# A change to a kernel

A Trainium2 kernel in raw Bass. Each change is traced through the code before it is run; then its result is given, and at the end why.

## The inputs

From the reference program:

~~~python
D_MODEL = 2048
BATCH = 1
SEQ = 512
DEPTH = 1
DEC_BATCH = 8
DEC_SEQ = 1
PAST_LEN = 2048
PAGE_SIZE = 128
WINDOWS = (128, 512, 2048)
DILATIONS = (1, 4, 16)
N_GROUPS = 3
A_HEADS = 8
A_HEAD_DIM = 128
A_QKV = N_GROUPS * A_HEADS * A_HEAD_DIM
A_WIDTH = A_HEADS * A_HEAD_DIM
R_HEADS = 8
R_KEY_DIM = 256
R_VAL_DIM = 256
R_QK = R_HEADS * R_KEY_DIM
R_WIDTH = R_HEADS * R_VAL_DIM
R_CHUNK = 128
PLE_DIM = 256
EPS = 1e-6
SPLITS = (A_QKV, A_QKV, A_QKV, A_WIDTH, R_QK, R_QK, R_WIDTH, R_WIDTH, D_MODEL, D_MODEL)
N_IN = 3 * A_QKV + A_WIDTH + 2 * R_QK + 2 * R_WIDTH + 2 * D_MODEL
kernel_name = 'hybrid_dilated_attn_retention_step'
_drawn_inputs = setup_inputs
def setup_inputs(seed: int = 0) -> dict:
    key = jax.random.key(seed)
    ks = jax.random.split(key, 20)
    f32 = jnp.float32
    def nrm(k, shape, scale):
        return scale * jax.random.normal(k, shape, f32)
    def win_shape(w):
        return (DEPTH, DEC_BATCH, min(w, PAST_LEN), 2, A_HEADS, A_HEAD_DIM)
    return {
        'x_prompt': nrm(ks[0], (BATCH, SEQ, D_MODEL), 1.0),
        'x_sample': nrm(ks[1], (DEC_BATCH, DEC_SEQ, D_MODEL), 1.0),
        'cache_win0': nrm(ks[2], win_shape(WINDOWS[0]), 1.0),
        'cache_win1': nrm(ks[3], win_shape(WINDOWS[1]), 1.0),
        'cache_win2': nrm(ks[4], win_shape(WINDOWS[2]), 1.0),
        'state_ret': nrm(ks[5], (DEPTH, DEC_BATCH, R_HEADS, R_KEY_DIM, R_VAL_DIM), 0.25),
        'p_prompt': nrm(ks[6], (DEPTH, BATCH, SEQ, PLE_DIM), 1.0),
        'p_sample': nrm(ks[7], (DEPTH, DEC_BATCH, DEC_SEQ, PLE_DIM), 1.0),
        'g_pre': 1.0 + nrm(ks[8], (DEPTH, D_MODEL), 0.02),
        'w_in': nrm(ks[9], (DEPTH, D_MODEL, N_IN), D_MODEL ** -0.5),
        'g_ret': 1.0 + nrm(ks[10], (DEPTH, R_WIDTH), 0.02),
        'w_a_out': nrm(ks[11], (DEPTH, A_WIDTH, D_MODEL), A_WIDTH ** -0.5),
        'w_r_out': nrm(ks[12], (DEPTH, R_WIDTH, D_MODEL), R_WIDTH ** -0.5),
        'w_o': nrm(ks[13], (DEPTH, D_MODEL, D_MODEL), D_MODEL ** -0.5),
        'g_post': 1.0 + nrm(ks[14], (DEPTH, D_MODEL), 0.02),
        'w_ple_gate': nrm(ks[15], (DEPTH, D_MODEL, D_MODEL), D_MODEL ** -0.5),
        'w_ple_proj': nrm(ks[16], (DEPTH, PLE_DIM, D_MODEL), PLE_DIM ** -0.5),
    }
def setup_inputs(seed=0):
    import zlib
    import numpy as np
    out = dict(_drawn_inputs(seed))
    spreads = {}
    factors = {}
    for name, (base, spread) in spreads.items():
        noise = np.random.default_rng([zlib.crc32(name.encode()), seed]).standard_normal(out[name].shape)
        drawn = base * np.exp(spread * noise) if base else spread * noise
        out[name] = __import__('jax').numpy.asarray(drawn.astype(out[name].dtype))
    for name, factor in factors.items():
        out[name] = (out[name] * factor).astype(out[name].dtype)
    return out
~~~

## The kernel

This version passes the check below. Parts that the changes do not touch are left out, as marked.

~~~python
from contextlib import ExitStack
import numpy as np
import concourse.bass as bass
from concourse import mybir
from concourse.alu_op_type import AluOpType as ALU
F32 = mybir.dt.float32
F32R = mybir.dt.float32r
ACT = mybir.ActivationFunctionType
AX = mybir.AxisListType
P = 128
D = 2048
KD = D // P
T = 512
TB = T // P
NS = 8
TC = T + NS
HC = TC // 2
H = 8
# ... lines 19 to 24 left out
RK = 256
# ... lines 26 to 43 left out
    def due(self, s, skip=0):
        self.n[id(s)] = self.n.get(id(s), 0) + 1 + skip
        return self.units.get(id(s), 1) * self.n[id(s)]
# ... lines 47 to 54 left out
class FillsRead:
    def __init__(self, fills):
        self.fills, self.n = fills, {}
# ... lines 58 to 67 stand in the diff
       "A1": [("raw", c, m) for m in range(2) for c in (2, 3)]}
AHEAD = 6
class Pair:
# ... lines 71 to 76 stand in the diff
          c_ident, c_dist, c_slope, c_decay, c_kdec, c_bias, c_gamma, c_move,
          y_prompt, y_sample, win0p, win1p, win2p, ret_p, win0s, win1s, win2s, ret_s):
# ... lines 79 to 87 left out
    def sem(name):
        return stack.enter_context(nc.semaphore(name))
    def att_pairs(h):
        q, k, v = ([base + g * 1024 + h * P for g in range(G)] for base in (QA, KA, VA))
        return [(q[0], q[1]), (k[0], k[1]), (q[2], k[2]), (v[0], v[1]), (v[2], ZA + h * P)]
    pairs = []
# ... lines 94 to 100 stand in the diff
            add_pair("F" if h == 0 and j < 2 else "S", w_in, cols)
    for h in range(H):
        for base in (QR, KR, VR, ZR):
            add_pair("S", w_in, (base + h * RK, base + h * RK + P))
    for i in range(KD // 2):
# ... lines 106 to 117 stand in the diff
    WR, WO, PL = WA + KD // 2, WA + KD, WA + KD + KD // 2
    WG = PL + 1
    N_ALL = pairs[-1].first + pairs[-1].n
    op_of = {p.first + n: (p, n) for p in pairs for n in range(p.n)}
    U = stack.enter_context(nc.sbuf_tensor("moving", [P, 2, KD, TC], F32R))
    W = stack.enter_context(nc.sbuf_tensor("weights", [P, AHEAD, 2, 4, P], F32R))
    raw = stack.enter_context(nc.sbuf_tensor("raw_weights", [P, 2, 8, 2, P], F32))
# ... lines 125 to 129 left out
    over_zs = nc.sbuf_tensor("turned_input", [P, 2, 2, TC], F32R)
# ... lines 131 to 134 left out
    POOL_F = 15824
    pool_f = stack.enter_context(nc.sbuf_tensor("stage_buffers", [P, POOL_F], F32))
# ... lines 137 to 142 left out
    V = stack.enter_context(nc.sbuf_tensor("combined_moving", [P, 2, 3, 4, HC], F32R))
    tmp_w = stack.enter_context(nc.sbuf_tensor("combined_weights", [P, 4, P], F32))
    part = stack.enter_context(nc.sbuf_tensor("partial_sums", [P, 3, HC], F32))
    acc = stack.enter_context(nc.psum_tensor("acc", [P, 2, 2, 512], F32))
# ... lines 147 to 185 left out
    k_rows, k_q = t(NS, HD), t(NS, HD)
# ... lines 187 to 192 stand in the diff
    sm = [t(T - P * j) for j in range(TB)]
# ... lines 194 to 209 left out
    M, X = t(KD, TC), t(8, TC)
    sg_in, tmp = t(2, TC), t(TC)
# ... lines 212 to 215 left out
    sqb, sqsum, nrs = sg_in, tmp, sg_in[:, 0, :]
# ... lines 217 to 226 left out
    s_wload = sems("weights_loaded", 2)
    s_sum = sem("weight_sums_ready")
    s_whi = sem("weights_hi")
    s_wready = sem("weights_ready")
    s_used = sem("weights_used")
    s_accfree = sems("acc_free", 2)
# ... lines 233 to 237 left out
    s_sq = sem("squares_ready")
# ... lines 239 to 242 left out
    s_uhi = sem("moving_hi")
    s_mov = sem("moving_ready")
    s_block = sem("moving_blocks_combined")
    s_vhi = sem("combined_hi")
    s_comb = sem("combined_ready")
# ... lines 248 to 313 left out
    s_tile = sems("tile_loaded_in_slot_", 8)
# ... lines 315 to 320 stand in the diff
    s_h = sem("h_ready")
# ... lines 322 to 339 left out
    def raw_chunk(c, m):
        return raw[:, c // 2, 4 * (c % 2):4 * (c % 2) + 4, m, :]
# ... lines 342 to 356 left out
    loads_due, read_until, at = {}, {}, [0, 0]
    last_read = [-1, -1]
    for p in pairs:
        for half in halves_of(p):
# ... lines 361 to 376 left out
    N_COPIES = NS * (16 + 4 + 1)
# ... lines 378 to 383 stand in the diff
    @block.sync
    def _(sp):
# ... lines 386 to 391 left out
        def load(p, half):
            if read_until[p.nth, half] >= 0:
                sp.wait_ge(s_wready, read_until[p.nth, half] + 1)
            if p.mode == "P":
                for k in range(2):
                    rows = w_proj[0][k * P:(k + 1) * P, half * 8 * P:(half + 1) * 8 * P]
                    sp.dma_start(raw[:, half, :, k, :], rows.rearrange("p (n c) -> p n c", c=P)).then_inc(s_wload[half], 16)
# ... lines 399 to 401 left out
            if adjacent(p):
                sp.dma_start(raw[:, half].rearrange("p k m c -> p k (m c)"), rows[:, :, p.cols[0]:p.cols[0] + 2 * P]
                             ).then_inc(s_wload[half], 16)
            else:
                for m in range(2):
                    sp.dma_start(raw[:, half, :, m, :], rows[:, :, p.cols[m]:p.cols[m] + P]).then_inc(s_wload[half], 16)
# ... lines 408 to 436 left out
    def _(pe):
        count = Count(UNITS)
        halfcols = [(0, HC), (HC, TC)]
        passes = [(0, 0), (0, 1), (1, 0)]
        def moving(first, half):
            a, b = halfcols[half]
            return lambda up, kk: U[:, up, first + kk, a:b]
        def combined(n):
            return lambda up, kk: V[:, up, n, kk, :]
        def product(g, m, half, mov, start, stop):
            for kk in range(4):
                for n, (wp, up) in enumerate(passes):
                    mm = pe.matmul(acc[:, m, half, 0:HC], W[:, g % AHEAD, wp, kk, :], mov(up, kk),
                                   start=(start and kk == 0 and n == 0), stop=(stop and kk == 3 and n == 2),
                                   skip_group_check=True)
            return mm
        def both_halves(g, m, first, start, stop, tiles_due=None):
            for kk in range(4):
                if tiles_due:
                    pe.wait_ge(s_mov, tiles_due[first + kk])
# ... lines 457 to 462 left out
        def acc_ready(m):
            pe.wait_ge(s_accfree[m], count.due(s_accfree[m]))
        def strassen_pair(p, hooks):
            g = p.first
            for n in range(p.n):
# ... lines 468 to 492 stand in the diff
                    if n == 7:
                        pe.wait_ge(s_read, 3 * p.sums + 3)
                    mm = product(g + n, m, 1, moving(4 * k, 1), False, k == 1)
                mm.then_inc(s_used, 1)
        def plain_pair(p, hooks, due=None):
            g, seen, first_of = p.first, {}, [True, True]
            left = [sum(o[2] == m for o in OPS[p.mode]) for m in range(2)]
            for n, (_, c, m) in enumerate(OPS[p.mode]):
                for f in hooks.get(n, ()):
                    f()
                pe.wait_ge(s_wready, g + n + 1)
                if first_of[m]:
                    acc_ready(m)
                left[m] -= 1
                tile = 4 * c if p.w is not w_a else 8 + 4 * (c % 2)
                mm = both_halves(g + n, m, tile, first_of[m], left[m] == 0, None if c in seen else due)
                first_of[m], seen[c] = False, True
                mm.then_inc(s_used, 1)
# ... lines 511 to 549 left out
        def scores_near(half):
# ... lines 551 to 553 left out
            for b in (2 * half, 2 * half + 1):
                k0, k1 = max(b - 1, 0) * P, (b + 1) * P
# ... lines 556 to 603 left out
        attention_tail = {0: [lambda: prob_turn(2)], 1: [lambda: prob_turn(3)], 2: [lambda: head_rows(vT[:, 0, :], 0)],
# ... lines 605 to 726 left out
        for i in range(KD):
# ... lines 728 to 732 left out
            if i == 4:
# ... lines 734 to 742 stand in the diff
                pe.wait_ge(s_free[2 + j], count.due(s_free[2 + j]))
# ... lines 744 to 752 left out
        def square_means():
# ... lines 754 to 756 left out
            pe.matmul(aux[:, 0, 0:HC], mean_d[:], sqsum[:, 0:HC], start=True, stop=True)
# ... lines 758 to 765 stand in the diff
                square_means()
            pe.wait_ge(s_wready, pairs[PL].first + n + 1)
            acc_ready(n % 2)
            for k in range(2):
                for m, (wp, up) in enumerate(passes):
# ... lines 771 to 773 left out
            mm.then_inc(s_used, 1)
# ... lines 775 to 793 left out
                fills.add(f"sample out {n // 4}", n // 4)
# ... lines 795 to 800 stand in the diff
            if g >= AHEAD:
                act.wait_ge(s_used, g - AHEAD + 1)
            half = half_of(g)
# ... lines 804 to 811 stand in the diff
        act.sem_inc(s_accfree[1], 1)
# ... lines 813 to 815 left out
        junk = U[:, 1, 12:16, 0:T]
        for tb in range(TB):
# ... lines 818 to 821 left out
            for q in range(4):
                if q % 2 == 0:
                    act.wait_ge(s_full[q], filled.due(f"x{q}"))
                    act.activation(xT[:, 4 * q:4 * q + 4, tb * P:(tb + 1) * P],
                                   aux[:, q, :].rearrange("p (n c) -> p n c", n=4), ACT.Copy).then_inc(s_free[q], 1)
# ... lines 827 to 831 left out
        act.activation(row_r, row_ms, ACT.Sqrt, scale=1.0 / D, bias=eps[:, 0:1])
        act.drain().then_inc(s_rowsq, 1)
        act.wait_ge(s_full[0], filled.due("xs"))
        act.activation(xT[:, :, T:TC], aux[:, 0, 0:P].rearrange("p (n c) -> p n c", n=KD), ACT.Copy).then_inc(s_free[0], 1)
# ... lines 836 to 838 left out
        act.wait_ge(s_xt, count.due(s_xt, skip=1))
        act.wait_ge(s_full[0], filled.due("rstd"))
        act.activation(rstd[:, 0:T], aux[:, 0, :], ACT.Copy).then_inc(s_free[0], 1)
        act.activation(rstd[:, T:TC], aux[:, 1, 0:NS], ACT.Copy).then_inc(s_free[1], 1)
        act.drain().then_inc(s_std, 1)
        for n in range(KD):
            act.wait_ge(s_u, count.due(s_u))
            act.activation(U[:, 0, FIRST_KS[n], :], utmp[:, n % 4, :], ACT.Copy).then_inc(s_uhi, 1)
# ... lines 847 to 849 left out
            return zs[:, tile * NS:(tile + 1) * NS]
# ... lines 851 to 861 stand in the diff
                if n >= split:
                    hi(g + n + AHEAD)
        def scale_of(p):
            return RK ** -0.5 if RET <= p.nth < GATE and (p.nth - RET) % 4 == 1 else 1.0
        def rows_copy(dst, ready, free):
            act.wait_ge(s_full[3], filled.due("head rows"))
            act.wait_ge(free, count.due(free))
            act.activation(dst, aux[:, 3, :].rearrange("p (t c) -> p t c", t=TB), ACT.Copy).then_inc(s_free[3], 1)
# ... lines 870 to 884 left out
        def prob_copy(m):
# ... lines 886 to 891 left out
            act.activation(dst, aux[:, bank, 0:dst.shape[-1]], ACT.Copy).then_inc(s_free[bank], 1)
# ... lines 893 to 897 left out
        def keep_columns(h):
            act.wait_ge(s_zT, 9 * (h + 1))
            act.activation(zs[:, 0:9 * H * NS].rearrange("p (n h b) -> p n h b", n=9, h=H)[:, :, h:h + 1, :],
                           zh.rearrange("p (n o b) -> p n o b", n=9, o=1), ACT.Copy)
            act.drain().then_inc(s_zcopy, 1)
# ... lines 903 to 918 stand in the diff
                {1: [lambda: rows_copy(v_nat[:, 0], s_vnat, s_vfree[0])], 4: [gap_exps],
                 5: [lambda: rows_copy(v_nat[:, 1], s_vnat, s_vfree[1])], 10: [lambda: prob_copy(0), lambda: prob_copy(1)]},
            ]
            for j in range(5):
                steps(pairs[ATT + 5 * h + j], hooks[j], 0 if h or j else 4)
        def scaled_states(slot, h):
            act.wait_ge(s_rst[slot], count.due(s_rst[slot], skip=2 * QB - 1))
            a = r_st[:, slot].rearrange("p b j e -> p (b j e)")
            act.activation(a, a, ACT.Copy, scale=gam[:, h:h + 1]).then_inc(s_rgam, 1)
# ... lines 928 to 937 left out
        def ret_v_rows(e):
            act.wait_ge(s_full[e], filled.due("v rows"))
            act.activation(vn[:, :, e * P:(e + 1) * P], aux[:, e, :].rearrange("p (t c) -> p t c", t=TB),
                           ACT.Copy).then_inc(s_free[e], 1)
            act.drain().then_inc(s_vn, 1)
        def ret_squares(e):
            act.wait_ge(s_full[2 + e], filled.due(f"ret values {e}"))
            act.activation(rsq[:, e, :], aux[:, 2 + e, :], ACT.Square).then_inc(s_sq, 1)
# ... lines 946 to 1007 left out
        def ret_tiles(i):
            if i == 0:
                act.wait_ge(s_ysmp, 1)
                act.wait_ge(s_used, pairs[WA].first)
                sampled_tiles(ysmp_ret[:, 0:8], 0)
            act.wait_ge(s_tile[i], 16)
            y_tile(i, i)
        def last_ret_tiles():
            act.wait_ge(s_used, pairs[WR].first)
# ... lines 1017 to 1020 left out
        for i in range(KD // 2):
# ... lines 1022 to 1041 stand in the diff
            act.drain().then_inc(s_sq, 1)
        def turned_input():
            for j in range(2):
                act.wait_ge(s_full[2 + j], filled.due(f"p{j}"))
                act.activation(pT[0][:, j, 0:T], aux[:, 2 + j, :], ACT.Copy).then_inc(s_phi, 1)
            act.wait_ge(s_full[1], filled.due("ps"))
            act.activation(pT[0][:, :, T:TC], aux[:, 1, 0:2 * NS].rearrange("p (n c) -> p n c", n=2), ACT.Copy).then_inc(s_phi, 1)
        def projected_out(n):
            act.wait_ge(s_used, pairs[PL].first + n + 1)
            act.activation(halves(projected[n]), acc[:, n % 2, :, 0:HC], ACT.Copy).then_inc(s_accfree[n % 2], 1)
        def norm_std():
# ... lines 1053 to 1056 left out
            act.activation(nrs[:, 0:HC], aux[:, 0, 0:HC], ACT.Sqrt, bias=eps[:, 0:1]).then_inc(s_free[0], 1)
            act.activation(nrs[:, HC:TC], aux[:, 1, 0:HC], ACT.Sqrt, bias=eps[:, 0:1]).then_inc(s_free[1], 1)
            act.drain().then_inc(s_std, 1)
        def h_tile(n):
# ... lines 1061 to 1070 stand in the diff
            projected_out(n)
            hi(pairs[PL].first + n + AHEAD)
# ... lines 1073 to 1078 left out
        def ple_out(slot):
            act.wait_ge(s_full[slot], filled.due(f"out {slot}"))
            act.wait_ge(s_ofree[slot], count.due(s_ofree[slot]))
            act.activation(onat[:, slot, :], aux[:, slot, :], ACT.Copy).then_inc(s_free[slot], 1)
            act.drain().then_inc(s_onat, 1)
        def ple_gate(p, j):
            act.wait_ge(s_used, p.first + (4 * (j + 1) if p.mode == "N" else 7 + j))
            if p.nth > WG or j:
                act.wait_ge(s_out, 2 * (p.nth - WG) + j)
            act.activation(halves(sgt), acc[:, j, :, 0:HC], ACT.Sigmoid).then_inc(s_accfree[j], 1)
# ... lines 1089 to 1101 left out
    def _(dve):
        count, filled = Count(UNITS), FillsRead(fills)
        def lo(g):
# ... lines 1105 to 1127 stand in the diff
        dve.sem_inc(s_svfree, 1)
        dve.sem_inc(s_rhalf, 2)
        dve.memset(small[:, 184:256], 0.0)
        dve.sem_inc(s_sqadd, 2)
# ... lines 1132 to 1165 left out
        for m in range(KD + 2):
# ... lines 1167 to 1173 left out
            if n >= 0:
# ... lines 1175 to 1177 left out
                dve.tensor_tensor(U[:, 1, k, :], utmp[:, n % 4, :], U[:, 0, k, :].bitcast(F32),
                                  ALU.subtract).then_inc(s_mov, 1)
                if n in (9, 11, 13, 15):
                    lo(AHEAD + (n - 9) // 2)
        def put(out, bank, other_part, scale, order):
            if order:
                bank, other_part = by_residue(bank), None if other_part is None else by_residue(other_part)
            if other_part is None:
                return dve.tensor_copy(out, bank)
            return dve.scalar_tensor_tensor(out=out, in0=bank, scalar=scale, in1=other_part, op0=ALU.mult, op1=ALU.add)
        PARTS = {(0, 0): 2, (0, 1): 0, (1, 0): 1, (1, 1): 2}
# ... lines 1189 to 1195 stand in the diff
                return
            n = HC - NS
            if order:
                a = put(in_residue_order(dst[:, 0:T])[:, HC // RES:P], bank[:, 0:n],
                        None if more is None else more[:, 0:n], scale, True)
            else:
                a = put(dst[:, HC:TC], bank, more, scale, False)
            if sampled is not None:
                b = put(sampled, bank[:, n:HC], None if more is None else more[:, n:HC], scale, False)
                b.then_inc(s_accfree[m], 1)
            else:
                a.then_inc(s_accfree[m], 1)
            dve.drain().then_inc(ready, 1)
# ... lines 1209 to 1225 stand in the diff
                            evict(p, m, half, tiles[m])
                for f in hooks.get(n, ()):
                    f()
                if n >= split:
# ... lines 1230 to 1254 stand in the diff
            bank = g - 1
# ... lines 1256 to 1319 left out
        def rows_keep():
# ... lines 1321 to 1324 left out
        def sample_keys(g, h):
            dve.wait_ge(s_sk, count.due(s_sk, skip=1))
            dve.tensor_tensor(k_rows, k_rows, k_q, ALU.mult)
            dve.drain()
            at = h * NS + g * NR
            dve.tensor_reduce(scol[:, at:at + NS], k_rows, AX.X, ALU.add).then_inc(s_skfree, 1)
        def attention_output():
# ... lines 1332 to 1337 left out
            return zh[:, n * NS:(n + 1) * NS]
# ... lines 1339 to 1346 stand in the diff
                {3: [gaps], 4: [shares, normed]},
            ]
            tiles = [
# ... lines 1350 to 1494 left out
        def ret_head(h):
# ... lines 1496 to 1507 left out
            for j in range(4):
                steps(pairs[RET + 4 * h + j], kinds[j],
                      merged(j, hooks[j], state_hooks(h - 1) if h else {}, value_hooks(h - 2) if h >= 2 else {}),
                      scale=RK ** -0.5 if j == 1 else 1.0)
# ... lines 1512 to 1530 left out
        def y_tile(slot, n):
            dve.wait_ge(s_uhi, count.due(s_uhi))
            dve.tensor_tensor(U[:, 1, n, 0:T], X[:, slot, 0:T], U[:, 0, n, 0:T].bitcast(F32), ALU.subtract).then_inc(s_mov, 1)
# ... lines 1534 to 1536 left out
        def attention_tiles(n0):
# ... lines 1538 to 1541 left out
            if n0:
                dve.drain().then_inc(s_yinfree, 1)
        for i in range(KD):
# ... lines 1545 to 1557 left out
            mine[7] = [*mine.get(7, []), buffer_free]
# ... lines 1559 to 1564 stand in the diff
            dve.tensor_tensor(halves(M[:, 2 * i + j, :]), acc[:, j, :, 0:HC], halves(sg_in[:, j, :]), ALU.mult
                              ).then_inc(s_accfree[j], 1)
        def ret_tiles(i):
            if i == 0:
# ... lines 1569 to 1580 stand in the diff
            dve.drain()
            dve.tensor_tensor(halves(tmp), acc[:, j, :, 0:HC], halves(sg_in[:, j, :]), ALU.mult).then_inc(s_accfree[j], 1)
            dve.drain()
            mt = M[:, 2 * i + j, :]
            dve.tensor_tensor(mt, mt, tmp, ALU.add)
            dve.drain().then_inc(s_m, 1)
        def moving_lo(n, src):
# ... lines 1588 to 1601 stand in the diff
        def add_squares(i, j):
            dve.drain()
            dve.wait_ge(s_sq, count.due(s_sq))
            dve.tensor_tensor(sqsum, sqsum, sqb[:, j, :], ALU.add).then_inc(s_sqadd, 1)
            if i == KD // 2 - 1 and j == 1:
                dve.drain().then_inc(s_sqsum, 1)
        def turned_input():
            for j in range(2):
                dve.wait_ge(s_phi, j + 1)
                dve.tensor_tensor(pT[1][:, j, 0:T], aux[:, 2 + j, :], pT[0][:, j, 0:T].bitcast(F32),
                                  ALU.subtract).then_inc(s_free[2 + j], 1)
                dve.drain().then_inc(s_plo, 1)
            dve.wait_ge(s_phi, 3)
# ... lines 1615 to 1625 stand in the diff
        g = pairs[PL].first + AHEAD
# ... lines 1627 to 1642 left out
        def ple_unit(i, j):
# ... lines 1644 to 1648 left out
            dve.tensor_tensor(outT[:, j, :], etmp, M[:, 2 * i + j, :], ALU.add).then_inc(s_out, 1)
# ... lines 1650 to 1656 left out
    def _(pool):
        count = Count(UNITS)
# ... lines 1659 to 1801 left out
        def gate_loads(which, i):
            q = (WA, WR)[which] + i
            for j in range(2):
                pool.wait_ge(s_accfree[j], 1 + q)
                pool.dma_start(sg_in[:, j, :], sg_scr[which, 2 * i + j]).then_inc(s_sgin[j], 16)
        gate_loads(0, 0)
        pool.wait_ge(s_yinfree, 1)
# ... lines 1809 to 1816 left out
        for kv in range(2):
            for g in range(G):
                at = ((1 + kv) * G + g) * NS
                pool.dma_start(wins[g][0, :, WIN[g] - 1, kv],
# ... lines 1821 to 1827 stand in the diff
            pool.wait_ge(s_tile[n % 8], 16 * (3 + n // 8))
            pool.wait_ge(s_mr, count.due(s_mr))
            pool.tensor_tensor(M[:, n, :], X[:, n % 8, :], M[:, n, :], ALU.add).then_inc(s_h, 1)
# ... lines 1831 to 1897 left out
~~~

## The check

Each version is built for the chip and then run in the instruction-level simulator with its race detector on. The run must end, and the outputs must be finite and agree with the reference within bounds. A version can fail by a data race, a semaphore race, a deadlock, NaN or inf, wrong values, a read of memory that it has not written, or a refusal by the build. The simulator fills memory that was never written with NaN and refuses most reads of bytes that still belong to an earlier tile. The race detector takes semaphore waits and drains, with what follows from them, as order. Queue order serves between TensorE's matmuls and transposes, except in the row-tile case below; on another engine it does not order a compute instruction's write after an earlier compute instruction's read, whatever the distance. It also counts as data races, when nothing orders them, two engines on one PSUM bank and 32-partition quadrant, reads included; two matmuls from different row tiles of one tiling mode into one bank and quadrant; and two Pool instructions in which different Q7 cores both read or both write the same 16 partitions, the cores being counted from each operand's start partition. A wait on an engine's compute instruction covers its earlier compute instructions. Most reads of SBUF or PSUM bytes last written under another tensor's name are refused, padding included.

## Change 1, to the kernel above

~~~diff
--- before.py
+++ after.py
@@ -58,10 +58,16 @@
     def due(self, name):
         self.n[name] = self.n.get(name, -1) + 1
         return self.fills.of[name][self.n[name]]
-OPS = {"S": [("raw", 2, 1), ("raw", 2, 0), ("sum", 0), ("raw", 3, 1), ("sum", 0), ("raw", 3, 1), ("raw", 3, 0),
-             ("raw", 0, 0), ("raw", 1, 0), ("raw", 0, 1), ("raw", 1, 1)],
+def blocks_only(c):
+    return [("raw", c, 1, "M1"), ("raw", c, 0, "M7"), ("sum", 0, 0, "M5"), ("sum", 0, 0, "M6"), ("raw", c + 1, 0, "M4"),
+            ("raw", c + 1, 1, "M2"), ("raw", c + 1, 1, "M3")]
+OPS = {"S": [("raw", 2, 1, "M1"), ("raw", 2, 0, "M7"), ("sum", 0, 0, "M5"), ("raw", 3, 1, "M2"), ("sum", 0, 0, "M6"),
+             ("raw", 3, 1, "M3"), ("raw", 3, 0, "M4"),
+             ("raw", 0, 0, ""), ("raw", 1, 0, ""), ("raw", 0, 1, ""), ("raw", 1, 1, "")],
+       "S0": blocks_only(0), "S1": blocks_only(2),
        "N": [("raw", c, m) for m in range(2) for c in range(4)],
        "L": [("raw", c, m) for c in range(4) for m in range(2)],
+       "O": [("raw", c, m) for c in (2, 0, 1, 3) for m in range(2)],
        "F": [("raw", c, m) for c in (2, 3, 0, 1) for m in range(2)],
        "P": [("two", n // 8, n % 8) for n in range(KD)],
        "A0": [("raw", c, m) for m in range(2) for c in (0, 1)],
@@ -71,6 +77,8 @@
     def __init__(self, mode, w, cols, first, nth):
         self.mode, self.w, self.cols, self.first, self.nth = mode, w, cols, first, nth
         self.n = len(OPS[mode])
+        self.blocks = mode[0] == "S"
+        self.products = [o[3] for o in OPS[mode]] if self.blocks else [""] * self.n
         self.sums = 0
 def build(nc, x_prompt, x_sample, cache0, cache1, cache2, state, p_prompt, p_sample, g_pre, w_in, g_ret,
           w_a, w_r, w_o, g_post, w_gate, w_proj,
@@ -94,7 +102,7 @@
     def add_pair(mode, w, cols):
         first = pairs[-1].first + pairs[-1].n if pairs else 0
         p = Pair(mode, w, cols, first, len(pairs))
-        p.sums = sum(x.mode == "S" for x in pairs)
+        p.sums = sum(x.blocks for x in pairs)
         pairs.append(p)
     for h in range(H):
         for j, cols in enumerate(att_pairs(h)):
@@ -106,12 +114,13 @@
         for base in (GA, GB):
             add_pair("S", w_in, (base + 2 * i * P, base + 2 * i * P + P))
     for i in range(KD // 2):
-        add_pair(f"A{i % 2}", w_a, (2 * i * P, 2 * i * P + P))
+        add_pair(f"{'A' if i < 3 else 'S'}{i % 2}", w_a, (2 * i * P, 2 * i * P + P))
     for w in (w_r, w_o, w_gate):
         if w is w_gate:
             add_pair("P", w_proj, None)
         for i in range(KD // 2):
-            add_pair("L" if w is w_gate and i == 0 else "N", w, (2 * i * P, 2 * i * P + P))
+            mode = "L" if i == 0 and w is w_gate else "O" if i == 0 and w is w_o else "N" if i < 2 or w is w_gate else "S"
+            add_pair(mode, w, (2 * i * P, 2 * i * P + P))
     ATT, RET = 0, 5 * H
     GATE = RET + 4 * H
     WA = GATE + KD
@@ -187,6 +196,7 @@
     row_buf = mean_d
     t = carve(9 * TC + 6 * T)
     blocks = t(4, 4, HC)
+    blocks_a, blocks_x = (pool_f[:, a * TC:(a + 8) * TC].rearrange("p (b k c) -> p b k c", b=4, k=4) for a in (8, KD))
     t = carve()
     rq, rk, rv, rz = t(2, TC), t(2, TC), t(2, TC), t(2, TC)
     ks, vn = t(TB, RK), t(TB, RK)
@@ -315,6 +325,7 @@
     s_yinfree = sem("y_in_read")
     s_sgin = sems("gate_in_loaded", 2)
     s_m = sem("merged_ready")
+    s_yo = sem("output_tile_ready")
     s_sqadd = sem("squares_added")
     s_sqsum = sem("square_sums_ready")
     s_mr = sem("normed_y_ready")
@@ -378,6 +389,7 @@
     NEAR = [(b, kb) for kb in range(TB) for b in range(kb, min(kb + 2, TB))]
     def near_col(b, kb):
         return 0 if b == 0 else (2 * b - 1) * P + (kb - b + 1) * P
+    MERGED_KS = [*range(8, 12), *range(8), *range(12, KD)]
     FIRST_KS = [*range(8, KD), *range(8)]
     fills = Fills()
     block = stack.enter_context(nc.Block())
@@ -468,25 +480,26 @@
                 for f in hooks.get(n, ()):
                     f()
                 pe.wait_ge(s_wready, g + n + 1)
-                if n == 0:
+                name = p.products[n]
+                if name == "M1":
                     acc_ready(0)
                     mm = product(g + n, 0, 1, moving(8, 0), True, True)
-                elif n == 1:
+                elif name == "M7":
                     mm = product(g + n, 0, 0, combined(1), True, True)
-                elif n == 2:
+                elif name == "M5":
                     acc_ready(1)
                     mm = product(g + n, 1, 1, moving(8, 1), True, True)
-                elif n == 3:
-                    mm = product(g + n, 1, 0, moving(12, 0), True, False)
-                elif n == 4:
+                elif name == "M2":
+                    mm = product(g + n, 1, 0, moving(12, 0), True, p.n == 7)
+                elif name == "M6":
                     pe.wait_ge(s_read, 3 * p.sums + 1)
                     mm = product(g + n, 0, 1, combined(0), False, True)
-                elif n == 5:
+                elif name == "M3":
                     pe.wait_ge(s_read, 3 * p.sums + 2)
-                    mm = product(g + n, 1, 1, moving(12, 1), False, False)
-                elif n == 6:
+                    mm = product(g + n, 1, 1, moving(12, 1), False, p.n == 7)
+                elif name == "M4":
                     pe.wait_ge(s_read7, p.sums + 1)
-                    mm = product(g + n, 0, 0, combined(2), False, False)
+                    mm = product(g + n, 0, 0, combined(2), False, p.n == 7)
                 else:
                     m, k = divmod(n - 7, 2)
                     product(g + n, m, 0, moving(4 * k, 0), False, k == 1)
@@ -734,9 +747,19 @@
                 hooks[3] = [sample_norm]
             strassen_pair(pairs[GATE + i], hooks)
         for q in range(WA, WR):
-            plain_pair(pairs[q], {}, {8 + n: KD + n + 1 for n in range(H)} if q == WA else None)
+            if not pairs[q].blocks:
+                plain_pair(pairs[q], {}, {8 + n: KD + n + 1 for n in range(H)} if q == WA else None)
+                continue
+            if q == WA + 3:
+                pe.wait_ge(s_comb, 4 * 2)
+            strassen_pair(pairs[q], {})
         for q in range(WR, WO):
-            plain_pair(pairs[q], {}, {n: KD + H + n + 1 for n in range(KD)} if q == WR else None)
+            if not pairs[q].blocks:
+                plain_pair(pairs[q], {}, {n: KD + H + n + 1 for n in range(KD)} if q == WR else None)
+                continue
+            if q == WR + 2:
+                pe.wait_ge(s_comb, 4 * 3)
+            strassen_pair(pairs[q], {})
         def input_turns():
             pe.wait_ge(s_xload[5], count.due(s_xload[5], skip=1))
             for j in range(2):
@@ -758,8 +781,12 @@
             pe.matmul(aux[:, 1, 0:HC], mean_d[:], sqsum[:, HC:TC], start=True, stop=True).then_inc(s_full[0], 1)
             fills.add("norm", 0)
         for q in range(WO, PL):
-            plain_pair(pairs[q], {0: [input_turns]} if q == WO + 2 else {},
-                       {n: 2 * KD + H + n + 1 for n in range(KD)} if q == WO else None)
+            if not pairs[q].blocks:
+                plain_pair(pairs[q], {}, {k: 2 * KD + H + n + 1 for n, k in enumerate(MERGED_KS)} if q == WO else None)
+                continue
+            if q == WO + 2:
+                pe.wait_ge(s_comb, 4 * 4)
+            strassen_pair(pairs[q], {0: [input_turns]} if q == WO + 3 else {})
         pe.wait_ge(s_plo, 3)
         for n in range(KD):
             if n == 2:
@@ -795,6 +822,7 @@
     @block.scalar
     def _(act):
         count, filled = Count(UNITS), FillsRead(fills)
+        SUMS_BEFORE = {"M7": 2, "M5": 2, "M6": 3, "M3": 4}
         def hi(g):
             if g >= N_ALL:
                 return
@@ -804,8 +832,8 @@
             if half is not None:
                 act.wait_ge(s_wload[half], 16 * load_count(g))
             p, n = op_of[g]
-            if p.mode == "S" and n in (1, 2, 4, 5):
-                act.wait_ge(s_sum, 4 * p.sums + max(n - 1, 2))
+            if p.products[n] in SUMS_BEFORE:
+                act.wait_ge(s_sum, 4 * p.sums + SUMS_BEFORE[p.products[n]])
             src = source(g)
             act.activation(W[:, g % AHEAD, 0, 0:src.shape[1]], src, ACT.Copy).then_inc(s_whi, 1)
         act.sem_inc(s_accfree[0], 1)
@@ -851,11 +879,11 @@
         def steps(p, hooks, split=0):
             g = p.first
             for n in range(p.n):
-                if p.mode == "S" and n in (0, 2, 4):
+                if p.products[n] in ("M1", "M5", "M6"):
                     act.wait_ge(s_used, g + n + 1)
                     if n == 0:
                         act.wait_ge(s_accfree[1], 1 + p.nth)
-                    i, m = {0: (1, 0), 2: (0, 1), 4: (2, 0)}[n]
+                    i, m = {"M1": (1, 0), "M5": (0, 1), "M6": (2, 0)}[p.products[n]]
                     act.activation(part[:, i, :], acc[:, m, 1, 0:HC], ACT.Copy, scale=scale_of(p)).then_inc(s_read, 1)
                 for f in hooks.get(n, ()):
                     f()
@@ -903,16 +931,17 @@
         def attention_tail(h):
             return {0: [lambda: keep_columns(h)], 1: [lambda: prob_copy(2)], 2: [lambda: prob_copy(3)],
                     3: [lambda: rows_copy(v_nat[:, 2], s_vnat, s_vfree[2])], 4: [lambda: head_gate(h)]}
-        def combine_hi(n):
-            act.wait_ge(s_block, 1)
-            act.activation(V[:, 0, n], blocks[:, (3, 1, 2)[n]], ACT.Copy).then_inc(s_vhi, 1)
-        def combine_first_hi():
-            act.wait_ge(s_used, pairs[1].first + 2)
+        def combine_hi(stage, blocks):
+            act.wait_ge(s_block, stage)
+            for n in range(3):
+                act.activation(V[:, 0, n], blocks[:, (3, 1, 2)[n]], ACT.Copy).then_inc(s_vhi, 1)
+        def combine_first_hi(p, n, blocks):
+            act.wait_ge(s_used, p.first + n)
             act.activation(U[:, 0, 8:12, HC:TC], blocks[:, 0], ACT.Copy).then_inc(s_vhi, 1)
         for h in range(H):
             hooks = [
-                attention_tail(h - 1) if h else {5: [lambda: [combine_hi(n) for n in range(3)]]},
-                {} if h else {2: [combine_first_hi]},
+                attention_tail(h - 1) if h else {5: [lambda: combine_hi(1, blocks)]},
+                {} if h else {2: [lambda: combine_first_hi(pairs[1], 2, blocks)]},
                 {1: [lambda: rows_copy(k_nat[:, 0], s_knat, s_kfree[0])], 4: [lambda: rows_copy(k_nat[:, 1], s_knat, s_kfree[1])],
                  6: [lambda: exps(0)]},
                 {4: [lambda: rows_copy(k_nat[:, 2], s_knat, s_kfree[2])], 8: [lambda: exps(1)]},
@@ -1022,20 +1051,34 @@
             mine = {2: [lambda: ret_tiles(i)]}
             if i == 0:
                 mine[0] = [lambda: gate_sigmoids(KD - 1)]
+            if i == 1:
+                mine[1] = [lambda: combine_hi(2, blocks_a)]
+            if i == 2:
+                mine[3] = [lambda: combine_first_hi(pairs[WA + 2], 3, blocks_a)]
             steps(pairs[WA + i], mine)
-        def merged_tiles(c):
-            act.wait_ge(s_used, pairs[WO - 1].first + 5 + c)
+        def merged_tiles(c, n):
+            act.wait_ge(s_used, pairs[WO - 1].first + n)
             for n in range(4 * c, 4 * c + 4):
                 act.wait_ge(s_m, n + 1)
                 act.activation(U[:, 0, n, :], M[:, n, :], ACT.Copy).then_inc(s_uhi, 1)
         for i in range(KD // 2):
-            mine = {0: [last_ret_tiles]} if i == 0 else {}
+            mine = {}
+            if i == 0:
+                mine = {0: [last_ret_tiles], 7: [lambda: combine_hi(3, blocks_x)]}
+            if i == 1:
+                mine = {7: [lambda: combine_first_hi(pairs[WR + 1], 7, blocks_x)]}
             if i == KD // 2 - 1:
-                mine = {4: [lambda: merged_tiles(0)], 5: [lambda: merged_tiles(1)], 6: [lambda: merged_tiles(2)],
-                        7: [lambda: merged_tiles(3)]}
+                mine = {7: [lambda: merged_tiles(2, 7)], 10: [lambda: merged_tiles(0, 10)]}
             steps(pairs[WR + i], mine)
+        merged_tiles(1, 11)
+        merged_tiles(3, 11)
+        def output_squares(i, j):
+            act.wait_ge(s_yo, count.due(s_yo))
+            act.wait_ge(s_sqadd, count.due(s_sqadd))
+            act.activation(sqb[:, j, :], M[:, 2 * i + j, :], ACT.Square)
+            act.drain().then_inc(s_sq, 1)
         def output_tile(i, j):
-            act.wait_ge(s_used, pairs[WO + i].first + 4 * (j + 1))
+            act.wait_ge(s_used, pairs[WO + i].first + (4 * (j + 1) if i else 7 + j))
             act.activation(halves(M[:, 2 * i + j, :]), acc[:, j, :, 0:HC], ACT.Copy)
             act.wait_ge(s_sqadd, count.due(s_sqadd))
             act.activation(halves(sqb[:, j, :]), acc[:, j, :, 0:HC], ACT.Square).then_inc(s_accfree[j], 1)
@@ -1061,10 +1104,19 @@
             act.wait_ge(s_h, n + 1)
             act.activation(U[:, 0, n, :], M[:, n, :], ACT.Copy).then_inc(s_uhi, 1)
         for i in range(KD // 2):
-            mine = {3: [lambda: output_tile(i, 0)], 7: [lambda: output_tile(i, 1)]}
-            if i == 2:
-                mine[1] = [turned_input]
+            if i < 2:
+                mine = {3: [lambda: output_tile(i, 0)], 7: [lambda: output_tile(i, 1)]} if i else {
+                    7: [lambda: output_tile(i, 0), lambda: output_tile(i, 1), lambda: combine_hi(4, blocks_x)]}
+                if i == 1:
+                    mine[7] = [*mine[7], lambda: combine_first_hi(pairs[WO + 1], 7, blocks_x)]
+            else:
+                mine = {9: [lambda: output_squares(i, 0)]}
+                if i > 2:
+                    mine[1] = [lambda: output_squares(i - 1, 1)]
+                if i == 3:
+                    mine[3] = [turned_input]
             steps(pairs[WO + i], mine)
+        output_squares(KD // 2 - 1, 1)
         for n in range(KD):
             if n == 1:
                 norm_std()
@@ -1105,23 +1157,24 @@
             if g >= N_ALL:
                 return
             p, n = op_of[g]
-            strassen = p.mode == "S"
-            if strassen and n == 0:
-                dve.wait_ge(s_wload[1], 16 * loads_due[p.nth, 1])
+            name = p.products[n]
+            base = {"S": 2, "S0": 0, "S1": 2}.get(p.mode)
+            if name == "M1":
+                dve.wait_ge(s_wload[base // 2], 16 * loads_due[p.nth, base // 2])
                 dve.drain()
-                dve.tensor_tensor(tmp_w[:], raw_chunk(2, 0), raw_chunk(3, 0), ALU.add).then_inc(s_sum, 1)
+                dve.tensor_tensor(tmp_w[:], raw_chunk(base, 0), raw_chunk(base + 1, 0), ALU.add).then_inc(s_sum, 1)
                 dve.drain()
-                dve.tensor_tensor(raw_chunk(2, 0), raw_chunk(2, 1), raw_chunk(2, 0), ALU.subtract).then_inc(s_sum, 1)
+                dve.tensor_tensor(raw_chunk(base, 0), raw_chunk(base, 1), raw_chunk(base, 0), ALU.subtract).then_inc(s_sum, 1)
             src = source(g)
             dve.wait_ge(s_whi, g + 1)
             dve.tensor_tensor(W[:, g % AHEAD, 1, 0:src.shape[1]], src, W[:, g % AHEAD, 0, 0:src.shape[1]].bitcast(F32),
                               ALU.subtract).then_inc(s_wready, 1)
-            if strassen and n == 2:
+            if name == "M5":
                 dve.drain()
-                dve.tensor_tensor(tmp_w[:], tmp_w[:], raw_chunk(2, 1), ALU.subtract).then_inc(s_sum, 1)
-            if strassen and n == 3:
+                dve.tensor_tensor(tmp_w[:], tmp_w[:], raw_chunk(base, 1), ALU.subtract).then_inc(s_sum, 1)
+            if name == "M2":
                 dve.drain()
-                dve.tensor_tensor(raw_chunk(3, 1), raw_chunk(3, 1), tmp_w[:], ALU.subtract).then_inc(s_sum, 1)
+                dve.tensor_tensor(raw_chunk(base + 1, 1), raw_chunk(base + 1, 1), tmp_w[:], ALU.subtract).then_inc(s_sum, 1)
         dve.sem_inc(s_skfree, 1)
         dve.sem_inc(s_svhalf, 1)
         dve.sem_inc(s_decfree, 1)
@@ -1189,7 +1242,7 @@
         def evict(p, m, half, tile, scale=1.0):
             dst, order, sampled, ready = tile
             bank = acc[:, m, half, 0:HC]
-            more = part[:, PARTS[m, half], :] if p.mode == "S" else None
+            more = part[:, PARTS[m, half], :] if p.blocks else None
             if half == 0:
                 out = in_residue_order(dst[:, 0:T])[:, 0:HC // RES] if order else dst[:, 0:HC]
                 put(out, bank, more, scale, order)
@@ -1209,17 +1262,21 @@
         def steps(p, tiles, hooks, scale=1.0, split=0):
             g = p.first
             for n in range(p.n):
-                if p.mode == "S":
+                if p.blocks:
                     if n == 3:
                         dve.wait_ge(s_read, 3 * p.sums + 2)
                         dve.scalar_tensor_tensor(out=part[:, 0, :], in0=acc[:, 0, 0, 0:HC], scalar=scale, in1=part[:, 0, :],
                                                  op0=ALU.mult, op1=ALU.add).then_inc(s_read7, 1)
-                    if n in (8, 10):
+                    if n in (p.n - 3, p.n - 1):
+                        m = (n - p.n + 3) // 2
                         dve.wait_ge(s_used, g + n + 1)
                         dve.wait_ge(s_read, 3 * p.sums + 3)
-                        for half in range(2):
-                            evict(p, n // 2 - 4, half, tiles[n // 2 - 4], scale)
-                elif tiles and n == 7:
+                        if callable(tiles):
+                            tiles(p, m)
+                        else:
+                            for half in range(2):
+                                evict(p, m, half, tiles[m], scale)
+                elif tiles and not callable(tiles) and n == 7:
                     for m in range(2):
                         dve.wait_ge(s_used, g + 7 + m)
                         for half in range(2):
@@ -1230,25 +1287,30 @@
                     lo(g + n + AHEAD)
         def zs_tile(tile):
             return zs[:, tile * NS:(tile + 1) * NS]
-        def combine_blocks():
+        def combine_sums():
             dve.wait_ge(s_xtst, 16 * KD)
             dve.drain()
-            for n, (k0, half) in enumerate(((8, 0), (8, 1), (12, 0), (12, 1))):
-                c = slice(half * HC, (half + 1) * HC)
-                dve.tensor_tensor(blocks[:, n], U[:, 0, k0:k0 + 4, c].bitcast(F32), U[:, 1, k0:k0 + 4, c].bitcast(F32), ALU.add)
-            dve.drain()
-            dve.tensor_tensor(blocks[:, 0], blocks[:, 1], blocks[:, 0], ALU.subtract)
-            dve.tensor_tensor(blocks[:, 1], blocks[:, 3], blocks[:, 1], ALU.subtract)
-            dve.drain()
+            for n in range(4):
+                block_sum(n, blocks)
+        def block_sum(n, blocks):
+            k0, half = ((8, 0), (8, 1), (12, 0), (12, 1))[n]
+            c = slice(half * HC, (half + 1) * HC)
+            dve.tensor_tensor(blocks[:, n], U[:, 0, k0:k0 + 4, c].bitcast(F32), U[:, 1, k0:k0 + 4, c].bitcast(F32), ALU.add)
+        def block_differences(part_of, blocks):
+            dve.drain()
+            if part_of == 0:
+                dve.tensor_tensor(blocks[:, 0], blocks[:, 1], blocks[:, 0], ALU.subtract)
+                dve.tensor_tensor(blocks[:, 1], blocks[:, 3], blocks[:, 1], ALU.subtract)
+                return
             dve.tensor_tensor(blocks[:, 3], blocks[:, 3], blocks[:, 0], ALU.subtract)
             dve.drain()
             dve.tensor_tensor(blocks[:, 2], blocks[:, 2], blocks[:, 3], ALU.subtract)
             dve.drain().then_inc(s_block, 1)
-        def combine_lo(n):
-            dve.wait_ge(s_vhi, n + 1)
+        def combine_lo(n, stage, blocks):
+            dve.wait_ge(s_vhi, 4 * stage - 3 + n)
             dve.tensor_tensor(V[:, 1, n], blocks[:, (3, 1, 2)[n]], V[:, 0, n].bitcast(F32), ALU.subtract).then_inc(s_comb, 1)
-        def combine_first_lo():
-            dve.wait_ge(s_vhi, 4)
+        def combine_first_lo(stage, blocks):
+            dve.wait_ge(s_vhi, 4 * stage)
             dve.tensor_tensor(U[:, 1, 8:12, HC:TC], blocks[:, 0], U[:, 0, 8:12, HC:TC].bitcast(F32),
                               ALU.subtract).then_inc(s_comb, 1)
         def masked_far(g, h):
@@ -1339,8 +1401,10 @@
         dve.wait_ge(s_dist, count.due(s_dist, skip=2))
         for h in range(H):
             hooks = [
-                {5: [rows_keep], 7: [attention_output]} if h else {2: [combine_blocks], 6: [lambda: [combine_lo(n) for n in range(3)]]},
-                {2: [lambda: sample_keys(0, h - 1)], 8: [lambda: sample_keys(1, h - 1)]} if h else {3: [combine_first_lo]},
+                {5: [rows_keep], 7: [attention_output]} if h else {
+                    2: [combine_sums], 3: [lambda: block_differences(0, blocks), lambda: block_differences(1, blocks)],
+                    6: [lambda: [combine_lo(n, 1, blocks) for n in range(3)]]},
+                {2: [lambda: sample_keys(0, h - 1)], 8: [lambda: sample_keys(1, h - 1)]} if h else {3: [lambda: combine_first_lo(1, blocks)]},
                 {2: [lambda: masked_near(0, h)], 3: [lambda: masked_near(1, h), lambda: maxima(0)], 7: [lambda: masked_far(1, h)],
                  9: [lambda: sample_keys(2, h - 1)] if h else []},
                 {6: [lambda: masked_far(2, h), lambda: maxima(1)], 10: [spread_stats]},
@@ -1559,6 +1623,17 @@
             later = {(a + 4, n): f for (a, n), f in value_hooks(H - 1).items()}
             steps(pairs[GATE + i], [(buf[:, e, :], False, None, s_pre) for e in range(2)],
                   merged(i, mine, state_hooks(H - 1), value_hooks(H - 2), later))
+        def summed(p, m, out):
+            for half in range(2):
+                a = dve.scalar_tensor_tensor(out=out[:, half * HC:(half + 1) * HC], in0=acc[:, m, half, 0:HC], scalar=1.0,
+                                             in1=part[:, PARTS[m, half], :], op0=ALU.mult, op1=ALU.add)
+            return a
+        def att_summed(p, m):
+            dve.wait_ge(s_sgin[m], count.due(s_sgin[m]))
+            dve.drain()
+            summed(p, m, tmp)
+            dve.drain()
+            dve.tensor_tensor(M[:, 2 * (p.nth - WA) + m, :], tmp, sg_in[:, m, :], ALU.mult).then_inc(s_accfree[m], 1)
         def att_unit(i, j):
             dve.wait_ge(s_used, pairs[WA + i].first + 2 * (j + 1))
             dve.wait_ge(s_sgin[j], count.due(s_sgin[j]))
@@ -1569,12 +1644,36 @@
                 sampled_tiles(ysmp_ret[:, 0:8], 0)
             y_tile(i, i)
         for i in range(KD // 2):
-            steps(pairs[WA + i], None, {1: [lambda: att_unit(i, 0)], 2: [lambda: ret_tiles(i)], 3: [lambda: att_unit(i, 1)]})
+            p = pairs[WA + i]
+            if p.blocks:
+                steps(p, att_summed, {2: [lambda: ret_tiles(i)]})
+                continue
+            mine = {1: [lambda: att_unit(i, 0)], 2: [lambda: ret_tiles(i)], 3: [lambda: att_unit(i, 1)]}
+            if i == 0:
+                mine[0] = [lambda: [block_sum(n, blocks_a) for n in range(4)]]
+                mine[2] = [*mine[2], lambda: block_differences(0, blocks_a)]
+            if i == 1:
+                mine[0] = [lambda: block_differences(1, blocks_a)]
+                mine[3] = [*mine[3], lambda: combine_lo(0, 2, blocks_a), lambda: combine_lo(1, 2, blocks_a)]
+            if i == 2:
+                mine[0] = [lambda: combine_lo(2, 2, blocks_a)]
+                mine[3] = [*mine[3], lambda: combine_first_lo(2, blocks_a)]
+            steps(p, None, mine)
         def last_ret_tiles():
             sampled_tiles(ysmp_ret[:, 8:16], 8)
             for n in range(8):
                 y_tile(n, 8 + n)
             dve.drain().then_inc(s_yinfree, 1)
+        def ret_summed(p, m):
+            dve.wait_ge(s_sgin[m], count.due(s_sgin[m]))
+            dve.drain()
+            summed(p, m, tmp)
+            dve.drain()
+            dve.tensor_tensor(tmp, tmp, sg_in[:, m, :], ALU.mult).then_inc(s_accfree[m], 1)
+            dve.drain()
+            mt = M[:, 2 * (p.nth - WR) + m, :]
+            dve.tensor_tensor(mt, mt, tmp, ALU.add)
+            dve.drain().then_inc(s_m, 1)
         def ret_unit(i, j):
             dve.wait_ge(s_used, pairs[WR + i].first + 4 * (j + 1))
             dve.wait_ge(s_sgin[j], count.due(s_sgin[j]))
@@ -1588,14 +1687,27 @@
             dve.wait_ge(s_uhi, count.due(s_uhi))
             dve.tensor_tensor(U[:, 1, n, :], src[:, n, :], U[:, 0, n, :].bitcast(F32), ALU.subtract).then_inc(s_mov, 1)
         for i in range(KD // 2):
+            p = pairs[WR + i]
+            if p.blocks:
+                mine = {}
+                if i == KD // 2 - 1:
+                    mine = {8: [lambda: [moving_lo(n, M) for n in range(8, 12)]], 10: [lambda: [moving_lo(n, M) for n in range(4)]]}
+                steps(p, ret_summed, mine)
+                continue
             mine = {3: [lambda: ret_unit(i, 0)], 7: [lambda: ret_unit(i, 1)]}
             if i == 0:
                 mine[0] = [last_ret_tiles]
-            if i == KD // 2 - 1:
-                for c in range(3):
-                    mine[4 + c] = [lambda c=c: [moving_lo(n, M) for n in range(4 * c, 4 * c + 4)]]
-                mine[7] = [lambda: ret_unit(i, 1), lambda: [moving_lo(n, M) for n in range(12, 16)]]
-            steps(pairs[WR + i], None, mine)
+                mine[4] = [lambda: block_sum(0, blocks_x), lambda: block_sum(1, blocks_x)]
+                mine[5] = [lambda: block_sum(2, blocks_x), lambda: block_sum(3, blocks_x)]
+                mine[6] = [lambda: block_differences(0, blocks_x)]
+                mine[7] = [*mine[7], lambda: block_differences(1, blocks_x)]
+            if i == 1:
+                for n in range(3):
+                    mine[1 + 2 * n] = [*mine.get(1 + 2 * n, []), lambda n=n: combine_lo(n, 3, blocks_x)]
+                mine[7] = [*mine[7], lambda: combine_first_lo(3, blocks_x)]
+            steps(p, None, mine)
+        for n in (*range(4, 8), *range(12, KD)):
+            moving_lo(n, M)
         dve.memset(mean_d[:], 1.0 / D)
         dve.memset(sqsum, 0.0)
         count.skip(s_sq, 2 * H)
@@ -1615,11 +1727,28 @@
             dve.tensor_tensor(pT[1][:, :, T:TC], aux[:, 1, 0:2 * NS].rearrange("p (n c) -> p n c", n=2),
                               pT[0][:, :, T:TC].bitcast(F32), ALU.subtract).then_inc(s_free[1], 1)
             dve.drain().then_inc(s_plo, 1)
+        def output_summed(p, m):
+            summed(p, m, M[:, 2 * (p.nth - WO) + m, :]).then_inc(s_accfree[m], 1)
+            dve.drain().then_inc(s_yo, 1)
         for i in range(KD // 2):
-            mine = {3: [lambda: add_squares(i, 0)], 7: [lambda: add_squares(i, 1)]}
-            if i == 2:
-                mine[2] = [turned_input]
-            steps(pairs[WO + i], None, mine)
+            if i == 0:
+                mine = {3: [lambda: block_sum(0, blocks_x), lambda: block_sum(1, blocks_x)],
+                        4: [lambda: block_sum(2, blocks_x), lambda: block_sum(3, blocks_x)],
+                        5: [lambda: block_differences(0, blocks_x)], 6: [lambda: block_differences(1, blocks_x)],
+                        7: [lambda: add_squares(i, 0), lambda: add_squares(i, 1)]}
+            elif i == 1:
+                mine = {n + 1: [lambda n=n: combine_lo(n, 4, blocks_x)] for n in range(3)}
+                mine[4] = [lambda: add_squares(i, 0)]
+                mine[7] = [lambda: add_squares(i, 1), lambda: combine_first_lo(4, blocks_x),
+                           lambda: dve.drain().then_inc(s_yinfree, 1)]
+            else:
+                mine = {10: [lambda: add_squares(i, 0)]}
+                if i > 2:
+                    mine[2] = [lambda: add_squares(i - 1, 1)]
+                if i == 3:
+                    mine[4] = [turned_input]
+            steps(pairs[WO + i], output_summed, mine)
+        add_squares(KD // 2 - 1, 1)
         def normed_tile(n):
             dve.scalar_tensor_tensor(out=M[:, n, :], in0=M[:, n, :], scalar=gpost[:, n:n + 1], in1=nrs,
                                      op0=ALU.mult, op1=ALU.mult).then_inc(s_mr, 1)
@@ -1821,7 +1950,7 @@
                                row_scr[:, at:at + NS].rearrange("h b d -> b h d")).then_inc(s_newrow, 16)
         for i in range(KD // 2):
             gate_loads(1, i)
-        pool.wait_ge(s_yinfree, 2)
+        pool.wait_ge(s_yinfree, 3)
         for n in range(8):
             pool.dma_start(X[:, n, :], xt_scr[n]).then_inc(s_tile[n], 16)
         for n in range(KD):
~~~

### Trace

1. The hunks in order.
 - `OPS`, `blocks_only`, `Pair`: named Strassen products, seven-product modes S0/S1, order "O".
 - Pair list: w_a pairs 3 to 7 become S0/S1; w_r and w_o pairs 2 to 7 become S; w_o pair 0 becomes O.
 - `blocks_a`, `blocks_x`: views of `pool_f` at 8*TC and 16*TC.
 - `s_yo` and `MERGED_KS` are new.
 - PE: dispatch by name, waits on `s_comb` for 8, 12 and 16.
 - ACT: `SUMS_BEFORE`, `combine_hi`, `merged_tiles`, `output_squares`.
 - DVE: `lo`, `evict`, `steps`, `block_sum`, `block_differences`, `att_summed`, `ret_summed`, `output_summed`.
 - Pool: `s_yinfree` threshold becomes 3.

2. Do the weight sums keep their order in a seven-product pair? The order is M1, M7, M5, M6, M4, M2, M3. DVE makes sums 1 and 2 at M1, 3 after M5's low part, 4 after M2's. ACT waits for 2, 2, 3 and 4 at M7, M5, M6 and M3. The in-place write of `raw_chunk(base + 1, 1)` follows M2's low part, which waited on `s_whi`, and a drain. In S the values equal the former `max(n - 1, 2)`. `halves_of`, `source` and the row selection of the loads are left out.

3. Are the PSUM banks separate in that order? M1 goes to (0,1), M7 to (0,0), M5 to (1,1). M6 re-enters (0,1) after `s_read` +1, M4 re-enters (0,0) after `s_read7`, and M3 re-enters (1,1) after `s_read` +2. DVE evicts m=0 at n=4 with `s_used` g+5, when M7+M4 and M1+M6 are complete, and m=1 at n=6 with g+7. `part` is reused only after `s_accfree[1]` reaches 1 + p.nth. Starts and stops match `p.n == 7`. These banks are ordered.

4. Can the waits form a cycle? In a seven-product pair ACT reads at n=0, 2 and 3, needing weights already made six ops earlier. DVE at n=3 needs two ACT reads, and PE's M4 needs that DVE step. At WR+0 n=7 ACT waits for `s_block` 3, which DVE gives after `ret_unit(0, 1)`; PE needs only weights through first+7, prepared long before. No cycle appears.

5. Does the stage-2 combination overwrite something live? `blocks_a` covers M tiles 8 to 15, and `att_summed` first reaches M[8] at WA+4, after `combine_first_lo` at WA+2 and a drain. ACT changes U[:, 0, 8:12, HC:TC] after `s_used` first+3 of WA+2; mode A0 reads tiles 8 to 11 last at n=2. `s_vhi` runs 5, 6, 7, 8 and `s_comb` reaches 8 before WA+3. Earlier tenants of that pool range, and the placement of `attention_tiles`, are left out. PE tenants are covered by the last GATE eviction's `s_used` wait.

6. Stage 3 in X: `last_ret_tiles` at WR+0 hook 0 reads all X slots and ends with `dve.drain().then_inc(s_yinfree, 1)`. `block_sum` at hooks 4 and 5 comes after that drain, so both the U reads and the overwritten X bytes are ordered. ACT overwrites the right half of tiles 8 to 11 after first+7 of WR+1; mode N reads them last at n=6. Pool reloads X only after `s_yinfree` 3, given at WO+1 hook 7 after the last `blocks_x` read. This closes.

7. Merged tiles: in the last WR pair tiles 8 to 11 are free after op 6, 0 to 3 after op 9, 4 to 7 after op 10. ACT uses waits 7, 10, 11, 11 in the order 8-11, 0-3, 4-7, 12-15. DVE uses the same order, as does `MERGED_KS`. The `s_mov` thresholds for O (chunks 2, 0, 1, 3) agree.

8. Stage 4 reads those tiles on DVE itself. The writer is `U[:, 1, n, :]` in `moving_lo`. Tiles 8 to 11 are written at hook 8 of WR+7; `ret_summed` for m=1 drains afterwards, so `block_sum(0)` and `block_sum(1)` at WO+0 hook 3 are ordered. Tiles 12 to 15 come later, from `for n in (*range(4, 8), *range(12, KD)): moving_lo(n, M)`, after the last drain of the WR loop. Then come `dve.memset(mean_d[:], 1.0 / D)`, `dve.memset(sqsum, 0.0)` and WO+0's steps.

9. Does anything order those writes before `4: [lambda: block_sum(2, blocks_x), lambda: block_sum(3, blocks_x)]`? That call reads U[:, 1, 12:16] with a bare `tensor_tensor`. Before hook 4, steps n=0 to 3 run `lo` for WO+0 ops 6 and 7 and WO+1 ops 0 and 1. Their product names are "", so none of the drains in `lo` runs. WO+0 is not `blocks`, and `callable(tiles)` skips the eviction branch. `block_sum` has no drain, unlike `combine_sums`, and `block_differences` drains only at hook 5.

10. Could a wait close it indirectly? The last `lo` before the hook waits for `s_whi` of op first+9. ACT's `hi` for it waited for `s_used` first+4, so PE ops 0 to 3 are done. In O those are chunks 2 and 0, whose `s_mov` waits reach only MERGED_KS position 7, tile 3. Chunk 3 (tiles 12 to 15) is first waited for at op 6, and no later evidence of it reaches DVE before hook 4. The `s_uhi` waits concern ACT's halves. So the low parts are written and read on DVE with neither drain nor covering semaphore. The Trainium skill's VectorE page warns that the per-op flush does not make a same-engine read after write safe and that a semaphore or an intervening op is wanted. Several ops intervene here, so stale values are unlikely, but the detector takes only waits and drains as order.

11. Remaining places: `output_summed` increments `s_accfree[m]` on its second half, which covers the first, then drains for `s_yo`. `output_squares` waits on `s_yo` and `s_sqadd`. `turned_input` moves to WO+3 on all three engines. `tmp` in `att_summed` and `ret_summed` is fenced by drains, and `sg_in` is released by the multiply that reads it. These close.

12. Weighing: banks, counts and the aliases traced hold. The unfenced read of U[:, 1, 12:16] at WO+0 hook 4 follows from program text on every schedule. Numbers would probably stay right, so the forecast is a data race report. The doubt is whether the detector credits distance for a read after a write on one engine.

Verdict before the run: it fails with a data race (chance of passing: 33 in 100).

### Result

The version failed with a data race.

~~~text
RaceCondition: Single-core race (core 0)
READ(moving) without proper synchronization with prior op WRITE(moving) which is DVE instruction #3072, but this READ is only synchronized with DVE instructions through #3067.
Prior Instruction I-38119 : DVE TensorTensor wait:S[moving_hi]>=56 out=[dt.float32r@moving_set+14560:[[16640, 128], [1, 520]]] in=[dt.float32@stage_buffers_set+6240:[[15824, 128], [1, 520]], dt.float32@moving_set+6240:[[16640, 128], [1, 520]]] op=AluOpType.subtract  update:S[moving_ready]++1
Current Instruction I-38138 : DVE TensorTensor out=[dt.float32@stage_buffers_set+10400:[[15824, 128], [1, 1040]]] in=[dt.float32@moving_set+6240:[[16640, 128], [520, 4], [1, 260]], dt.float32@moving_set+14560:[[16640, 128], [520, 4], [1, 260]]] op=AluOpType.add 
~~~

## Trying a fix

Steps 8 to 10 found this. Write #3072 at `moving_set+14560` is the low part of tile 12 from the last `moving_lo` loop; the read is `block_sum(2, blocks_x)` at WO+0 hook 4, ordered only through #3067, tile 3. One drain after that loop covers tiles 12 to 15.

~~~diff
--- before.py
+++ after.py
@@ -1709,4 +1709,5 @@
         for n in (*range(4, 8), *range(12, KD)):
             moving_lo(n, M)
+        dve.drain()
         dve.memset(mean_d[:], 1.0 / D)
         dve.memset(sqsum, 0.0)
~~~

The drain follows all eight remaining low parts, so both `block_sum(2, blocks_x)` and `block_sum(3, blocks_x)` come after their writes. It changes no semaphore count, takes no space and waits only on DVE's own work, so it adds no cycle. Stages 2 and 3 already read behind drains. The remaining risk is a second fault in WO that this one hid; the traced `s_comb`, `s_yo`, `s_sqadd` and `s_yinfree` counts close. Chance of passing: 87 in 100.

The patched version passed the check.

The run bears out that the added drain orders the reads of tiles 12 to 15 in `block_sum(2, blocks_x)` and `block_sum(3, blocks_x)`; those of tiles 8 to 11 were already ordered by step 8's drain. It shows no second fault; the patched version was not run on a chip. The try's "#3067, tile 3" is off by one: counted back from #3072 in program order, #3067 is the low part of the weights of WO+0's op 5, which `lo` makes at n=10 of WR+7 after tile 3 and before tile 4, so tile 3 is #3066. This is a cure. The drain also fences tiles 4 to 7, which no `block_sum` reads. The forecast's "Stages 2 and 3 already read behind drains" rests for stage 2 on left-out lines around `attention_tiles`; no other printed place needs mending.

## Why change 1 failed

The rule that decides is the check's own: on DVE a read of bytes that DVE wrote earlier needs a drain or a semaphore path back to the write, however many instructions stand between. Before the change `combine_blocks` ran `dve.drain()` ahead of its first sum, and no combination read the merged tiles.

On a chip harm is unlikely: the VectorE page of the Trainium skill reports that one intervening DVE op removed the stale read in its measurement, and several intervene here.

The trace in hindsight. The trace's forecast was right, and steps 8 to 10 decided it. One loose detail is in step 7, "tiles 8 to 11 are free after op 6": in the 11-product pair they are read last by M5, op 2, so the wait at 7 is merely later than needed. Step 12's doubt, whether distance counts for a read after a write on one engine, is settled: the detector gave no credit. Steps 2 and 5 rested partly on left-out lines (`source`, `halves_of`, earlier pool tenants); the run of the patched version reports nothing there.

To carry over. When a change splits a drained vector routine into pieces called from other hooks, check at each call site for a drain or a semaphore path between the same engine's last write of every operand and the piece that reads it.
